# A change to a kernel

A Trainium2 kernel in raw Bass. Each change is traced through the code before it is run; then its result is given, and at the end why.

## The inputs

From the reference program:

~~~python
D_MODEL = 1024
BATCH = 1
SEQ = 2048
DEPTH = 1
DEC_BATCH = 8
DEC_SEQ = 8
PAST_LEN = 8192
PAGE_SIZE = 128
MIX_WIDTH = D_MODEL
ATT_WIDTH = MIX_WIDTH // 2
HEAD_DIM = 64
N_HEADS = ATT_WIDTH // HEAD_DIM
POOL_WIDTH = MIX_WIDTH - ATT_WIDTH
POOL_WINDOWS = (2, 4, 8, 16)
N_POOL_GROUPS = len(POOL_WINDOWS)
POOL_GROUP_DIM = POOL_WIDTH // N_POOL_GROUPS
MAX_WINDOW = max(POOL_WINDOWS)
IN_WIDTH = 3 * ATT_WIDTH + N_HEADS + POOL_WIDTH
D_FF = ((8 * D_MODEL // 3 + 127) // 128) * 128
CONV_WIDTH = 3
Q_BLOCK = 128
LN_EPS = 1e-5
ATTN_SCALE = HEAD_DIM ** -0.5
ALPHA = (2 * DEPTH) ** 0.25
BETA = (8 * DEPTH) ** -0.25
FORGET_BIAS_MIN = 3.0
FORGET_BIAS_MAX = 10.0
FORGET_W_SCALE = 0.1
NEG_INF = -1e30
kernel_name = "hymba_fox_pool_convffn_step"
~~~

The reference program's inputs, by name, type and shape:

~~~text
x_prompt: float32 [1, 2048, 1024]
x_sample: float32 [8, 8, 1024]
cache_k: float32 [1, 640, 128, 8, 64]
cache_v: float32 [1, 640, 128, 8, 64]
cache_logf: float32 [1, 640, 128, 8]
state_pool: float32 [1, 8, 15, 512]
state_conv: float32 [1, 8, 2, 5632]
page_table: int32 [8, 64]
w_in: float32 [1, 1024, 2056]
b_f: float32 [1, 8]
w_pool: float32 [1, 4, 128, 128]
pool_scale: float32 [1, 512]
w_out: float32 [1, 1024, 1024]
ln1_g: float32 [1, 1024]
ln1_b: float32 [1, 1024]
w_up: float32 [1, 1024, 5632]
b_up: float32 [1, 5632]
w_conv: float32 [1, 3, 5632]
b_conv: float32 [1, 5632]
w_down: float32 [1, 2816, 1024]
ln2_g: float32 [1, 1024]
ln2_b: float32 [1, 1024]
~~~

## The kernel

This version passes the check below. Parts that the changes do not touch are left out, as marked.

~~~python
from contextlib import ExitStack
import numpy as np
import concourse.bass as bass
from concourse import mybir
F32 = mybir.dt.float32
BF16 = mybir.dt.bfloat16
F32R = mybir.dt.float32r
I32 = mybir.dt.int32
ALU = mybir.AluOpType
ACT = mybir.ActivationFunctionType
AXX = mybir.AxisListType.X
P = 128
D = 1024
DC = D // P
SEQ = 2048
NB, NT = 8, 8
S = NB * NT
# ... lines 18 to 25 left out
FF = 2816
FC = FF // P
# ... lines 28 to 30 left out
TILES = SEQ // P
# ... lines 32 to 35 left out
TB = 512
BLOCKS = SEQ // TB
ds = bass.ds
# ... lines 39 to 53 left out
class Link:
    def __init__(self, eng, sem):
        self.eng, self.sem, self.base, self.n = eng, sem, 0, 0
    def __call__(self, ins):
        self.n += 1
        ins.then_inc(self.sem, 1)
        self.eng.wait_ge(self.sem, self.base + self.n)
    def enter(self, base):
        self.base, self.n = base, 0
def stage_project(nc, io, sc, persist):
# ... lines 64 to 67 left out
    with ExitStack() as ctx:
# ... lines 69 to 88 left out
        stored = [m.sem("stored0"), m.sem("stored1")]
# ... lines 90 to 95 left out
        def _(sp):
# ... lines 97 to 102 left out
            def load(t, buf):
                sp.wait_ge(x_read, t - 1)
                sp.dma_start(xin[:, buf, :], io["x_prompt"][0, ds(t * P, P), :]).then_inc(x_in[buf], 16)
# ... lines 106 to 125 left out
            for par in range(2):
                sp.wait_ge(stored[par], 48 * (TILES // 2))
        @block.tensor
        def _(pe):
# ... lines 130 to 159 left out
            pe.wait_ge(w_in, 16 * (1 + DC))
# ... lines 161 to 182 left out
        def _(act):
            def x_out(t, par):
                act.wait_ge(x_read, t + 1)
                nc.scalar.copy(xT[:, par, 0:4, :], ps_x[:, 0, :].rearrange("p (c t) -> p c t", c=4)).then_inc(xT_act, 1)
            def groups(i, par, dst):
                for g in range(NG):
                    n = NG * par + g
                    if n % 2 == 0:
                        act.wait_ge(proj[0], NG * i + n // 2 + 1)
                        nc.scalar.copy(dst[:, GO[g]:GO[g] + GC[g]], ps_p[:, 0, 0:GC[g]]).then_inc(prow_act, 1)
            def store(t, i, par):
                row = prow[:, par, :]
                act.wait_ge(prow_act, NG * i + (3 if par == 0 else 5))
                act.wait_ge(prow_dve, NG * i + (2 if par == 0 else 5))
                act.dma_start(io["k_prompt"][ds(t * P, P), :], row[:, AW:2 * AW]).then_inc(stored[par], 16)
                act.dma_start(io["v_prompt"][ds(t * P, P), :], row[:, 2 * AW:3 * AW]).then_inc(stored[par], 16)
                act.wait_ge(trq, t + 1)
                act.wait_ge(trk, t + 1)
                act.dma_start(sc["qkT"][:, :, ds(t * P, P)].rearrange("a p t -> p a t"),
                              qkT[:, par, :, :]).then_inc(stored[par], 16)
            x_out(0, 0)
            with act.Fori(0, TILES // 2) as i:
                for par in range(2):
                    t = 2 * i + par
                    act.wait_ge(stored[par], 48 * i)
# ... lines 208 to 218 left out
        def _(dve):
# ... lines 220 to 224 left out
            def groups(i, par, dst):
                for g in range(NG):
                    n = NG * par + g
                    if n % 2 == 1:
                        dve.wait_ge(proj[1], NG * i + n // 2 + 1)
                        nc.vector.tensor_copy(dst[:, GO[g]:GO[g] + GC[g]], ps_p[:, 1, 0:GC[g]]).then_inc(prow_dve, 1)
            x_out(0, 0)
            with dve.Fori(0, TILES // 2) as i:
                for par in range(2):
                    t = 2 * i + par
                    dve.wait_ge(stored[par], 48 * i)
# ... lines 236 to 271 left out
def stage_gates_pool(nc, io, sc, persist):
    with ExitStack() as ctx:
# ... lines 274 to 280 left out
        before = m.sb("before", [P, P])
# ... lines 282 to 304 left out
        stored = m.sem("stored")
# ... lines 306 to 310 left out
        def _(sp):
# ... lines 312 to 320 left out
            sp.dma_start(sc["aug"][:, 1, :], onerow[:, :]).then_inc(stored, 16)
            sp.dma_start(sc["aug"][:, 2, :], onerow[:, :]).then_inc(stored, 16)
            sp.wait_ge(lf_ready, 1)
            lfv = lf[:, :].rearrange("p (t h) -> p t h", h=H)
            sp.dma_start(io["logf_prompt"].rearrange("(t p) h -> p t h", p=P), lfv[:, 0:TILES, :]).then_inc(stored, 16)
            sp.dma_start(io["logf_sample"], lfv[0:S, TILES, :]).then_inc(stored, 16)
            sp.wait_ge(cs_ready, 2)
            sp.dma_start(sc["aug"][:, 0, :].rearrange("h (t p) -> t h p", p=P), cs[:, 0, :]).then_inc(stored, 16)
            sp.dma_start(sc["aug"][:, 3, :].rearrange("h (t p) -> t h p", p=P), cs[:, 1, :]).then_inc(stored, 16)
            sp.dma_start(sc["negc_s"], css[:, :]).then_inc(stored, 16)
# ... lines 331 to 335 left out
            sp.wait_ge(stored, 16 * 7)
# ... lines 337 to 339 left out
        def _(dve):
            link = Link(dve, chain)
# ... lines 342 to 351 left out
            nc.vector.scalar_tensor_tensor(lf[:, :], f, 0.0, lp[:, :], ALU.min, ALU.subtract).then_inc(lf_ready, 1)
# ... lines 353 to 359 left out
            for g in range(G):
# ... lines 361 to 365 left out
                for k in range(g + 1):
                    sh = 1 << k
                    dst, dsts = (wa, sa) if k % 2 == 0 else (wb, sb_)
# ... lines 369 to 376 left out
                nc.vector.scalar_tensor_tensor(
                    pooled[:, g % 2, SEQ:].rearrange("p (b t) -> p b t", b=NB), srcs[:, :, MAXW - 1:],
                    0.5 ** (g + 1), uTs[:, g, :, MAXW - 1:], ALU.mult, ALU.subtract).then_inc(pooled_ready, 1)
# ... lines 380 to 409 left out
def stage_attention(nc, io, sc, persist):
# ... lines 411 to 416 left out
    def blocks(n, j):
        return min(4, order[n][1] + 1 - 4 * j)
    with ExitStack() as ctx:
# ... lines 420 to 424 left out
        row = m.sb("row", [P, 2, SEQ])
# ... lines 426 to 438 left out
        stored = [m.sem("stored0"), m.sem("stored1")]
# ... lines 440 to 508 left out
        def _(dve):
            link = Link(dve, chain)
            NL = 2 * NR
            def copy_logits(i, n):
# ... lines 513 to 521 left out
                link(nc.vector.reduce_max(top[:, k:k + 1], mx[:, k, 0:parts[n]], AXX))
                nc.vector.tensor_scalar(nbias[:, k:k + 1], top[:, k:k + 1], -SCALE, None, ALU.mult)\
                    .then_inc(max_ready, 1)
            with dve.Fori(0, H // 2) as i:
                link.enter(NL * i)
                copy_logits(i, 0)
                for n in range(NR):
# ... lines 529 to 531 left out
                    for j in range(parts[n]):
                        c, w = first[n] + j, blocks(n, j) * P
# ... lines 534 to 538 left out
                    link(nc.vector.reciprocal(rec[:, k:k + 1], total[:, k:k + 1]))
                    if n in (0, TILES):
                        dve.wait_ge(stored[par], 16 * i)
# ... lines 542 to 545 left out
        def _(act):
            def store(i, par):
                act.wait_ge(o_out, NR * i + TILES * (par + 1))
                act.dma_start(sc["att"].rearrange("(t p) (h d) -> p h t d", p=P, d=HD)[:, ds(2 * i + par, 1), :, :],
                              oh[:, par, :, :].unsqueeze(1)).then_inc(stored[par], 16)
            with act.Fori(0, H // 2) as i:
                for n in range(NR):
                    k, w = n % 2, (order[n][1] + 1) * P
                    act.wait_ge(max_ready, NR * i + n + 1)
                    nc.scalar.activation(row[:, k, 0:w], row[:, k, 0:w], ACT.Exp, bias=nbias[:, k:k + 1],
                                         scale=SCALE, accum_out=total[:, k:k + 1]).then_inc(exp_done, 1)
                    if n == TILES + 2:
                        store(i, 0)
                store(i, 1)
            for par in range(2):
                act.wait_ge(stored[par], 16 * H // 2)
class Norm:
    def __init__(self, nc, m, gain, shift):
# ... lines 564 to 568 left out
        self.scaled, self.normed, self.gained = m.sem("scaled"), m.sem("normed"), m.sem("gained")
    STEPS = 7
    def vector(self, dve, link, r, n, k, rows):
        nc, mv = self.nc, self.mv
        for h in range(2):
            nc.vector.bn_stats(self.stats[0:rows, h, :], r[:, h * 512:(h + 1) * 512]) if h == 0 else \
                link(nc.vector.bn_stats(self.stats[0:rows, h, :], r[:, h * 512:(h + 1) * 512]))
        nc.vector.memset(self.spare[0:rows, :], 0.0)
        link(nc.vector.bn_aggr(mv[0:rows, k, :], self.stats[0:rows, :, :].rearrange("p a b -> p (a b)")))
        var, root, inv, t1 = (x[0:rows, k:k + 1] for x in (self.var, self.root, self.inv, self.t1))
        nc.vector.tensor_scalar(var, mv[0:rows, k, 1:2], EPS, None, ALU.add).then_inc(self.var_ready, 1)
        dve.wait_ge(self.root_ready, n + 1)
        link(nc.vector.reciprocal(inv, root))
        link(nc.vector.tensor_tensor(t1, inv, inv, ALU.mult))
        link(nc.vector.tensor_tensor(t1, t1, var, ALU.mult))
        link(nc.vector.tensor_scalar(t1, t1, -0.5, 1.5, ALU.mult, ALU.add))
        link(nc.vector.tensor_tensor(inv, inv, t1, ALU.mult))
        nc.vector.tensor_scalar(r, r, mv[0:rows, k, 0:1], inv, ALU.subtract, ALU.mult).then_inc(self.normed, 1)
    def scalar(self, act, n, k, rows):
        act.wait_ge(self.var_ready, n + 1)
        self.nc.scalar.activation(self.root[0:rows, k:k + 1], self.var[0:rows, k:k + 1], ACT.Sqrt)\
            .then_inc(self.root_ready, 1)
    def pool(self, pool, r, n, rows):
        pool.wait_ge(self.normed, n + 1)
        self.nc.gpsimd.tensor_tensor(r, r, self.gain[0:rows, :], ALU.mult).then_inc(self.scaled, 1)
        pool.wait_ge(self.scaled, n + 1)
        self.nc.gpsimd.tensor_tensor(r, r, self.shift[0:rows, :], ALU.add).then_inc(self.gained, 1)
def stage_mix(nc, io, sc, persist, sample):
    tag, rows, tiles, xsrc = ("Ds", S, 1, "x_sample") if sample else ("Dp", P, TILES, "x_prompt")
    with ExitStack() as ctx:
        m = Mem(nc, ctx, tag)
        ident = persist["ident"]
        w = m.sb("w", [P, DC, D])
        gain, shift = m.sb("gain", [P, D]), m.sb("shift", [P, D])
        norm = Norm(nc, m, gain, shift)
        att = m.sb("att", [P, 2, AW])
        xin = m.sb("xin", [P, 2, D])
        eT = m.sb("eT", [P, 2, DC, P])
        r = m.sb("r", [P, 2, D])
        rT = m.sb("rT", [P, 2, DC, P])
# ... lines 609 to 616 left out
        y_done, y_read, x_read = m.sem("y_done"), m.sem("y_read"), m.sem("x_read")
        rT_done, rT_copied = m.sem("rT_done"), m.sem("rT_copied")
        stored = [m.sem("stored0"), m.sem("stored1")]
        chain = m.sem("chain")
        def schedule(fori, step, last):
            step(0, 0, 0, False)
            if tiles > 1:
                with fori(0, tiles // 2 - 1) as i:
                    step(2 * i + 1, i, 1, True)
                    step(2 * i + 2, i + 1, 0, True)
                step(tiles - 1, tiles // 2 - 1, 1, True)
            last(tiles - 1, (tiles - 1) // 2, (tiles - 1) % 2)
        block = ctx.enter_context(nc.Block())
        @block.sync
        def _(sp):
            for c in range(DC):
# ... lines 633 to 635 left out
            def load_x(t, par):
                src = io[xsrc].rearrange("b t d -> (b t) d")
                sp.dma_start(xin[0:rows, par, :], src if sample else src[ds(t * P, P), :]).then_inc(x_in[par], 16)
            def load_att(t, par):
                if not sample:
                    sp.dma_start(att[:, par, :], sc["att"][ds(t * P, P), :]).then_inc(a_in[par], 16)
            def load_pool(t, par):
                tile = TILES if sample else t
                sp.dma_start(eT[:, par, AC:DC, 0:rows], sc["poolT"][ds(tile, 1), :, :, 0:rows]
                             .rearrange("n p g t -> (n p) g t")).then_inc(p_in[par], 16)
            for t in range(min(2, tiles)):
                load_att(t, t)
                load_x(t, t)
                load_pool(t, t)
            if tiles > 1:
                with sp.Fori(1, tiles // 2) as i:
                    for par in range(2):
# ... lines 653 to 657 left out
                        sp.wait_ge(y_read, t - 1)
                        load_x(t, par)
        @block.tensor
        def _(pe):
            pe.wait_ge(w_in, 16 * DC)
            def normed_transposes(t, par):
                pe.wait_ge(norm.gained, t + 1)
                pe.wait_ge(rT_copied, t)
                for c in range(DC):
                    last = nc.tensor.transpose(ps_r[:, c // 4, (c % 4) * P:(c % 4) * P + rows],
                                               r[0:rows, par, c * P:(c + 1) * P], ident[0:rows, 0:rows])
# ... lines 669 to 675 left out
            def step(t, i, par, previous):
                pe.wait_ge(p_in[par], 16 * i + 16)
                pe.wait_ge(a_copied, t + 1)
                if not isinstance(t, int) or t >= 2:
                    pe.wait_ge(y_read, t - 1)
                for h in range(2):
                    for c in range(DC):
                        last = nc.tensor.matmul(ps_y[0:rows, par, h, :], eT[:, par, c, 0:rows],
                                                w[:, c, h * 512:(h + 1) * 512], start=c == 0, stop=c == DC - 1)
                last.then_inc(y_done, 1)
                if not isinstance(t, int) or t < tiles - 1:
# ... lines 687 to 689 left out
            if not sample:
                att_transposes(0, 0, 0)
            schedule(pe.Fori, step, lambda t, i, par: normed_transposes(t, par))
        @block.vector
        def _(dve):
            link = Link(dve, chain)
            def step(t, i, par, previous):
                link.enter(norm.STEPS * t)
                dve.wait_ge(x_in[par], 16 * i + 16)
                dve.wait_ge(y_done, t + 1)
                dve.wait_ge(stored[par], 32 * i)
                row = r[0:rows, par, :]
                for h in range(2):
                    last = nc.vector.scalar_tensor_tensor(row[:, h * 512:(h + 1) * 512], xin[0:rows, par, h * 512:(h + 1) * 512],
                                                          ALPHA, ps_y[0:rows, par, h, :], ALU.mult, ALU.add)
                last.then_inc(y_read, 1)
                dve.wait_ge(y_read, t + 1)
                norm.vector(dve, link, row, t, par, rows)
            schedule(dve.Fori, step, lambda t, i, par: None)
        @block.gpsimd
        def _(pool):
            pool.wait_ge(g_in, 32)
            schedule(pool.Fori, lambda t, i, par, previous: norm.pool(pool, r[0:rows, par, :], t, rows),
                     lambda t, i, par: None)
        @block.scalar
        def _(act):
            def finish(t, i, par):
                act.wait_ge(rT_done, t + 1)
                act.wait_ge(stored[par], 32 * i)
                for h in range(2):
                    last = nc.scalar.copy(rT[:, par, 4 * h:4 * h + 4, 0:rows],
                                          ps_r[:, h, :].rearrange("p (c t) -> p c t", c=4)[:, :, 0:rows])
                last.then_inc(rT_copied, 1)
                act.wait_ge(rT_copied, t + 1)
                row, tile = (SEQ, TILES) if sample else (t * P, t)
                act.dma_start(sc["x1"][ds(row, rows), :], r[0:rows, par, :]).then_inc(stored[par], 16)
                act.dma_start(sc["x1T"][ds(tile, 1), :, :, 0:rows].rearrange("n p c t -> (n p) c t"),
                              rT[:, par, :, 0:rows]).then_inc(stored[par], 16)
            def att_out(t, par):
                act.wait_ge(a_done, t + 1)
                nc.scalar.copy(eT[:, par, 0:AC, :], ps_a[:, :].rearrange("p (c t) -> p c t", c=AC)).then_inc(a_copied, 1)
            def step(t, i, par, previous):
                if not isinstance(t, int) or t < tiles - 1:
                    att_out(t + 1, 1 - par)
                norm.scalar(act, t, par, rows)
                if previous:
                    finish(t - 1, i if par else i - 1, 1 - par)
            if sample:
                nc.scalar.copy(eT[:, 0, 0:AC, 0:rows], persist["attT_s"][:, :, :]).then_inc(a_copied, 1)
            else:
                att_out(0, 0)
            schedule(act.Fori, step, finish)
            for par in range(min(2, tiles)):
                act.wait_ge(stored[par], 32 * ((tiles + 1) // 2))
def stage_prepare(nc, io, sc, persist):
    with ExitStack() as ctx:
# ... lines 746 to 776 left out
        stored, q_stored = m.sem("stored"), m.sem("q_stored")
# ... lines 778 to 780 left out
        def _(sp):
            for dst, name in ((sel[:, :, :], "c_seln"), (nmask[:, :], "c_nmask"), (rowmask[:, :], "c_rowmask"),
                              (later[:, :], "c_later"), (latep[:, :], "c_latep"), (ids[:, :], "page_rows")):
                sp.dma_start(dst, io[name]).then_inc(cin, 16)
# ... lines 785 to 794 left out
            with sp.Fori(0, NB // 2) as i:
                sp.wait_ge(wT_ready, i + 1)
                sp.dma_start(sc["wT"][ds(i, 1), :, :].rearrange("a p c -> (a p) c"), wT[:, :]).then_inc(stored, 16)
            sp.wait_ge(stored, 16 * NB // 2)
# ... lines 799 to 809 left out
        def _(dve):
            link = Link(dve, chain)
# ... lines 812 to 822 left out
            for b in range(4):
                for g in range(2):
                    part = slice(b * 32, (b + 1) * 32)
                    last = nc.vector.tensor_copy(
                        qbd[part, 4 * g:4 * g + 4, :, b, :].rearrange("p s f q -> p f s q"),
                        qT[part, g, :, :].rearrange("p f (s q) -> p f s q", s=4))
# ... lines 829 to 834 left out
            for i in range(NB // 2):
# ... lines 836 to 838 left out
                link(nc.vector.reduce_sum(tot[:, :], lin[:, i % 2, :].rearrange("p (t h) -> p h t", h=H), AXX))
# ... lines 840 to 847 left out
                if i:
                    dve.wait_ge(stored, 16 * i)
# ... lines 850 to 857 left out
        def _(pe):
# ... lines 859 to 861 left out
            for g in range(2):
                for st in range(2):
# ... lines 864 to 866 left out
                    for half in range(2):
                        for hs in range(4):
                            f = 2 * (4 * st + hs) + half
                            last = nc.tensor.matmul(out[32 * hs:32 * hs + 32, :], qT[0:32, g, f, :], kT[:, g, f, :],
                                                    start=False, stop=half == 1, skip_group_check=True)
# ... lines 872 to 890 left out
class Decode:
# ... lines 892 to 895 left out
        self.nc, self.io, self.sc, self.persist = nc, io, sc, persist
# ... lines 897 to 912 left out
        sem = m.sem
# ... lines 914 to 923 left out
    def consts(self, sp):
        for dst, name in ((self.sel[:, :, :], "c_sel"), (self.lsel[:, :, :], "c_lsel"), (self.osel[:, :, :], "c_osel"),
                          (self.ids[:, :], "page_ids")):
            sp.dma_start(dst, self.io[name]).then_inc(self.cin, 16)
    def load_seq(self, sp, s, i2, sp_):
# ... lines 929 to 931 left out
        sp.dma_start(self.qbd[:, sp_, :, :], self.sc["qbd"][ds(s, 1), :, :].rearrange("a p (f c) -> (a p) f c", f=16))\
            .then_inc(self.seq_in[sp_], 16)
        sp.dma_start(self.vnew[:, sp_, :], self.sc["vgrp"][ds(s, 1), :, :].rearrange("a t c -> (a t) c"))\
            .then_inc(self.seq_in[sp_], 16)
        sp.dma_start(self.wT[:, sp_, :], self.sc["wT"][ds(i2, 1), :, sp_ * 2048:(sp_ + 1) * 2048]
                     .rearrange("a p c -> (a p) c")).then_inc(self.seq_in[sp_], 16)
    def load_k(self, sp, s, u, buf):
        n = self.UN * s + u
        _, pages = self.nc.values_load_multi_w_load_instructions(
            self.ids[0:1, ds(4 * n, 4)], engines=(mybir.EngineType.SP,), min_val=0, max_val=NPOOL - 1)
        sp.wait_ge(self.k_turned, n + 1)
        for j in range(4):
            sp.dma_start(self.kin[:, buf, j, :], self.io["cache_k"][ds(pages[j], 1), :, :].rearrange("a t c -> (a t) c"))\
                .then_inc(self.k_in[buf], 16)
    def load_v(self, sp, s, u, buf):
        n = self.UN * s + u
        _, pages = self.nc.values_load_multi_w_load_instructions(
            self.ids[0:1, ds(4 * n, 4)], engines=(mybir.EngineType.SP,), min_val=0, max_val=NPOOL - 1)
        sp.wait_ge(self.pv_done, self.PARTS * s + u)
        for j in range(4):
            sp.dma_start(self.vin[32 * j:32 * j + 32, buf, :, :],
                         self.io["cache_v"][ds(pages[j], 1), :, :].rearrange("a (b t) c -> (a t) b c", b=4))\
# ... lines 954 to 974 left out
    def maximum(self, dve, s, sp_):
        nc, lg = self.nc, self.logits
        dve.wait_ge(self.exp_done, self.PARTS * s)
        nc.vector.tensor_copy(lg[:, sp_, :, NPG * 32:], self.persist["snew"][:, ds(s, 1), :, :]
# ... lines 979 to 998 left out
    def finish_dve(self, dve, s, sp_):
# ... lines 1000 to 1008 left out
        for hh in range(2):
            part = slice(64 * hh, 64 * hh + 64)
            last = nc.vector.tensor_copy(self.persist["attT_s"][part, :, ds(NT * s, NT)],
                                         self.ps_t[part, 2 * P + 16:2 * P + 80].rearrange("p (c e) -> p c e", c=AC)
                                         [:, :, NT * hh:NT * hh + NT])
        last.then_inc(self.out_dve, 1)
    def exp(self, act, s, u, par, sp_):
# ... lines 1016 to 1018 left out
        for st in range(2):
            last = self.nc.scalar.activation(self.ecur[:, par, st, :], self.logits[:, sp_, st, ds(u * P, P)], ACT.Exp,
                                             bias=self.nbias[:, sp_, st:st + 1], scale=SCALE,
                                             accum_out=self.sums[:, sp_, st, ds(u + 1, 1)])
# ... lines 1023 to 1033 left out
    def copy_s(self, act, s, u, par, sp_):
# ... lines 1035 to 1037 left out
        self.nc.scalar.copy(self.logits[:, sp_, :, ds(u * P, P)],
# ... lines 1039 to 1041 left out
    def qk(self, pe, s, u, par, sp_):
# ... lines 1043 to 1045 left out
        for st in range(2):
            out = self.ps_s[:, par, st * P:(st + 1) * P]
            nc.tensor.matmul(out, self.sel[:, st, :], self.wT[:, sp_, ds(u * P, P)], start=True, stop=False,
                             skip_group_check=True)
            for half in range(2):
                for hs in range(4):
                    f = 2 * (4 * st + hs) + half
                    last = nc.tensor.matmul(out[32 * hs:32 * hs + 32, :], self.qbd[:, sp_, f, :], self.kt[:, par, f, :],
                                            start=False, stop=half == 1, skip_group_check=True)
# ... lines 1055 to 1062 left out
    def pv(self, pe, s, u, turn, buf, par):
# ... lines 1064 to 1066 left out
        for b in range(4):
            for st in range(2):
                row = 64 * st + 32 * (b % 2)
                last = nc.tensor.matmul(self.ps_o[row:row + 32, 0:2 * P], self.pt[:, par, st, b, :],
# ... lines 1071 to 1108 left out
def stage_decode(nc, io, sc, persist):
    with ExitStack() as ctx:
# ... lines 1111 to 1134 left out
        def _(sp):
# ... lines 1136 to 1140 left out
            def v_step(half, s, u, turn, buf, par, sp_):
                if half == 1:
# ... lines 1143 to 1146 left out
            run(sp.Fori, k_step, v_step, boundary)
        @block.vector
        def _(dve):
# ... lines 1150 to 1153 left out
            def v_step(half, s, u, turn, buf, par, sp_):
                if half == 1:
# ... lines 1156 to 1162 left out
            run(dve.Fori, lambda s, u, turn, buf, par, sp_: d.turn_k(dve, s, u, turn, buf, par), v_step, boundary)
        @block.scalar
        def _(act):
            def v_step(half, s, u, turn, buf, par, sp_):
                if half == 0:
# ... lines 1168 to 1171 left out
            run(act.Fori, lambda s, u, turn, buf, par, sp_: d.copy_s(act, s, u, par, sp_), v_step, boundary)
        @block.tensor
        def _(pe):
# ... lines 1175 to 1177 left out
            def v_step(half, s, u, turn, buf, par, sp_):
                if half == 0:
# ... lines 1180 to 1186 left out
                    d.maximum_pe(pe, s)
                    if not isinstance(s, int) or s + 1 < NB:
                        d.seq_ready(pe, s + 1, i2 + sp_, 1 - sp_)
                    d.new_tokens_pe(pe, s, sp_)
            run(pe.Fori, lambda s, u, turn, buf, par, sp_: d.qk(pe, s, u, par, sp_), v_step, boundary)
def stage_ffn(nc, io, sc, persist, sample):
    tag, seqs, T, blocks, tiles, rows, y = ("Fs", NB, NT, 1, 1, S, "y_sample") if sample else \
        ("Fp", 1, TB, BLOCKS, TB // P, P, "y_prompt")
    N = seqs * T
    NP = max(N, P)
    state = "conv_sample" if sample else "conv_prompt"
    sweeps = 1 if sample else 2
# ... lines 1199 to 1205 stand in the diff
        norm = Norm(nc, m, gain, shift)
        x_hi, x_lo = m.sb("x_hi", [P, DC, N], F32R), m.sb("x_lo", [P, DC, N], F32R)
        r = m.sb("r", [P, ST, D])
        raw = m.sb("raw", [P, RAW, D])
        w_hi, w_lo = m.sb("w_hi", [P, 2, D], F32R), m.sb("w_lo", [P, 2, D], F32R)
        coef = m.sb("coef", [P, 2, 2, 5])
        h = m.sb("h", [P, 2, 2, seqs, 2 + T])
        cv = m.sb("cv", [P, 2, 2, N])
        g_hi, g_lo = m.sb("g_hi", [P, FC, NP], F32R), m.sb("g_lo", [P, FC, NP], F32R)
        hist = m.sb("hist", [P, FC, 2, seqs, 2])
        zero, spare = m.sb("zero", [P, 1]), m.sb("spare", [P, 1])
        ps_u = m.ps("u", [P, 2, 2, 512])
        ps_y = m.ps("y", [P, 2, 2, 512])
        g_in, x_in, r_in, s_in = m.sem("g_in"), m.sem("x_in"), m.sem("r_in"), m.sem("s_in")
        raw_in = [m.sem(f"raw_in{i}") for i in range(RAW)]
        coef_in = [m.sem("coef_in0"), m.sem("coef_in1")]
        lo_done, w_used, up_out, conv_read, tails = (m.sem(n) for n in ("lo_done", "w_used", "up_out", "conv_read", "tails"))
        hi_done, x_hi_done, x_lo_done = m.sem("hi_done"), m.sem("x_hi_done"), m.sem("x_lo_done")
        halos, gate_ready, gelu_done = m.sem("halos"), m.sem("gate_ready"), m.sem("gelu_done")
        prod_ready, g_hi_done, g_lo_done = m.sem("prod_ready"), m.sem("g_hi_done"), m.sem("g_lo_done")
# ... lines 1226 to 1236 stand in the diff
                    body(2 * j + par, FC * b + (2 * j + par), UNITS * b + (4 * j + 2 * par), j, par)
        block = ctx.enter_context(nc.Block())
        @block.sync
        def _(sp):
            sp.dma_start(gain[:, :], io["ln2_g"].partition_broadcast(P).rearrange("p a d -> p (a d)")).then_inc(g_in, 16)
            sp.dma_start(shift[:, :], io["ln2_b"].partition_broadcast(P).rearrange("p a d -> p (a d)")).then_inc(g_in, 16)
            if sample:
                sp.dma_start(hist[:, :, :, :, :], io["state_conv_t"]).then_inc(s_in, 16)
            def load_up(f, gv, unit, q):
                sp.wait_ge(lo_done, unit + 1)
                sp.dma_start(raw[:, q, :], io["w_up_t"][ds(f, 1), :, gv, :, :].rearrange("f p c k -> (f p) (c k)"))\
                    .then_inc(raw_in[q], 16)
            def load_down(f, unit, q):
                sp.wait_ge(lo_done, unit + 1)
# ... lines 1251 to 1262 stand in the diff
                                 .rearrange("f p g k -> (f p) g k")).then_inc(coef_in[par], 16)
                    for gv in range(2):
                        q = (2 * (1 - par) + gv) % RAW
                        load_up(f + 1, gv, unit + 2 + gv, q)
                with sp.Fori(0, FC // 2 - 1) as j:
                    for par in range(2):
                        chunk(2 * j + par, FC * b + (2 * j + par), UNITS * b + (4 * j + 2 * par), j, par)
                chunk(FC - 2, FC * b + FC - 2, UNITS * b + UP - 4, FC // 2 - 1, 0)
                sp.wait_ge(conv_read, FC * b + FC)
# ... lines 1272 to 1277 stand in the diff
                        for i in range(ST):
                            src = sc["x1"][SEQ:SEQ + S, :] if sample else sc["x1"][ds(TB * b + (ST * w + i) * P, P), :]
                            sp.dma_start(r[0:rows, i, :], src).then_inc(r_in, 16)
                for gv in range(2):
                    load_up(0, gv, UNITS * b + UNITS + gv, gv)
            over_blocks(sp, body)
            sp.wait_ge(tails, 2 + FC * blocks)
            sp.dma_start(io[state], hist[:, :, :, :, :]).then_inc(state_out, 16)
            sp.wait_ge(state_out, 16)
            sp.wait_ge(stored, 16 * tiles * blocks)
        @block.tensor
        def _(pe):
            def product(out, a_hi, a_lo, b_hi, b_lo, first, last):
# ... lines 1291 to 1300 stand in the diff
                        for c in range(DC):
                            cols = slice(c * P, (c + 1) * P)
                            last = product(ps_u[:, par, gv, 0:N], w_hi[:, gv, cols], w_lo[:, gv, cols],
                                           x_hi[:, c, :], x_lo[:, c, :], c == 0, c == DC - 1)
                        last.then_inc(w_used, 1)
                over_chunks(pe, b, chunk)
                for w in range(sweeps):
                    for f in range(FC):
                        unit = UNITS * b + (UP + w * FC + f)
                        s = (w * FC + f) % 2
                        pe.wait_ge(lo_done, unit + (RAW + 1))
                        if w == 0:
                            pe.wait_ge(g_lo_done, FC * b + f + 1)
# ... lines 1314 to 1321 stand in the diff
                        last.then_inc(w_used, 1)
            if sample:
                pe.wait_ge(padded, 2)
            over_blocks(pe, body)
        @block.scalar
        def _(act):
            def hi(unit, q, s, turn):
                act.wait_ge(raw_in[q], 16 * turn + 16)
                act.wait_ge(w_used, unit + 1)
                nc.scalar.copy(w_hi[:, s, :], raw[:, q, :]).then_inc(hi_done, 1)
# ... lines 1332 to 1341 stand in the diff
                    act.wait_ge(coef_in[par], 16 * (FC // 2 * b + j) + 16)
                    for gv in range(2):
                        act.wait_ge(w_used, unit + (2 + gv + 1))
                        nc.scalar.activation(h[:, par, gv, :, 2:2 + T], ps_u[:, par, gv, 0:N].rearrange("p (s t) -> p s t", s=seqs),
                                             ACT.Identity, bias=coef[:, par, gv, 0:1]).then_inc(up_out, 1)
                        ahead = 2 * par + gv + 2
                        per = 1 if RAW == 4 else 2
                        hi(unit + (2 + gv), ahead % RAW, gv, TURNS * b + per * j + ahead // RAW)
                    act.wait_ge(gate_ready, n + 1)
                    nc.scalar.activation(cv[:, par, 0, :], cv[:, par, 0, :], ACT.Gelu_apprx_tanh).then_inc(gelu_done, 1)
# ... lines 1352 to 1404 stand in the diff
                            if tap == 0:
# ... lines 1406 to 1415 stand in the diff
                    nc.vector.tensor_tensor(cv[:, par, 0, :], cv[:, par, 0, :], cv[:, par, 1, :], ALU.mult).then_inc(prod_ready, 1)
                over_chunks(dve, b, chunk)
                def residual(w):
                    done = sweeps * b + (w + 1)
                    dve.wait_ge(r_in, 16 * ST * done)
                    dve.wait_ge(w_used, 2 + UNITS * b + UP + (w + 1) * FC)
                    for i in range(ST):
                        for half in range(2):
# ... lines 1424 to 1430 stand in the diff
                    norm.vector(dve, norm_link, r[0:rows, i, :], n, i, rows)
                for k in range(sweeps * FC):
                    if k == FC:
                        residual(0)
# ... lines 1435 to 1440 stand in the diff
            over_blocks(dve, body)
        @block.gpsimd
        def _(pool):
            if sample:
                pool.wait_ge(s_in, 16)
            else:
                nc.gpsimd.memset(hist[:, :, :, :, :], 0.0).then_inc(hist_ready, 1)
                pool.wait_ge(hist_ready, 1)
            pool.wait_ge(g_in, 32)
# ... lines 1450 to 1456 stand in the diff
                    pool.wait_ge(conv_read, n + 1)
                    pool.wait_ge(tails, n + 2)
                    absorb()
                    nc.gpsimd.tensor_copy(h[:, par, :, :, 0:2], kept).then_inc(halos, 1)
                    pool.wait_ge(halos, n + 1)
                    pool.wait_ge(up_out, 4 + 2 * n + 2)
                    absorb()
                    nc.gpsimd.tensor_copy(kept, h[:, par, :, :, T:T + 2]).then_inc(tails, 1)
                    pool.wait_ge(tails, 2 + n + 1)
                    pool.wait_ge(prod_ready, n + 1)
                    absorb()
                    part_hi = g_hi[:, ds(f, 1), 0:N].rearrange("p a n -> p (a n)")
                    nc.gpsimd.tensor_copy(part_hi, cv[:, par, 0, :]).then_inc(g_hi_done, 1)
                    pool.wait_ge(g_hi_done, n + 1)
                    absorb()
# ... lines 1472 to 1480 stand in the diff
    c = {}
    f = np.float32
    c["c_ident"] = np.eye(P, dtype=f)
    c["c_upto"] = (r[:, None] <= r[None, :]).astype(f)
    c["c_before"] = ((r[:, None] % H == r[None, :] % H) & (r[:, None] // H < r[None, :] // H)).astype(f)
    q = np.arange(S)
    c["c_uptos"] = ((q[:, None] // NT == q[None, :] // NT) & (q[:, None] <= q[None, :])).astype(f)
    t = np.arange(MAXW)
    wins = 2 ** (np.arange(G) + 1)
    c["c_cnt"] = np.broadcast_to(wins[:, None] / np.minimum(t[None, :] + 1, wins[:, None]), (P, G, MAXW)).astype(f).copy()
    c["c_later"] = (r[:, None] > r[None, :]).astype(f)
    c["c_latep"] = ((r[:, None] // NPG == r[None, :] // NPG) & (r[:, None] > r[None, :])).astype(f)
# ... lines 1493 to 1508 left out
def lay_out_ffn(a):
    f32 = np.ascontiguousarray
    cols = np.stack([a["b_up"][0]] + [a["w_conv"][0, j] for j in range(3)] + [a["b_conv"][0]])
    return {"w_up_t": f32(a["w_up"][0].reshape(DC, P, 2, FC, P).transpose(3, 1, 2, 0, 4)),
            "coef_t": f32(cols.reshape(5, 2, FC, P).transpose(2, 3, 1, 0)),
            "state_conv_t": f32(a["state_conv"][0].reshape(NB, 2, 2, FC, P).transpose(4, 3, 2, 0, 1))}
# ... lines 1515 to 1541 left out
OUTPUTS = {"y_prompt": (SEQ, D), "y_sample": (S, D), "k_prompt": (SEQ, AW), "v_prompt": (SEQ, AW),
           "logf_prompt": (SEQ, H), "pool_prompt": (MAXW - 1, PW), "conv_prompt": (P, FC, 2, 1, 2),
           "k_sample": (S, AW), "v_sample": (S, AW), "logf_sample": (S, H),
           "pool_sample": (NB, MAXW - 1, PW), "conv_sample": (P, FC, 2, NB, 2)}
SCRATCH = {"qkT": (2 * AC, P, SEQ), "q_s": (S, AW), "aug": (H, 4, SEQ), "negc_s": (S, H),
           "poolT": (TILES + 1, P, G, P), "att": (SEQ, AW), "x1": (SEQ + S, D), "x1T": (TILES + 1, P, DC, P),
# ... lines 1548 to 1564 left out
    io = {name: nc.dram_tensor(name, x.shape, mybir.dt.from_np(x.dtype), kind="ExternalInput").ap()
          for name, x in arrays.items()}
# ... lines 1567 to 1578 left out
~~~

## The check

Each version is built for the chip and then run in the instruction-level simulator with its race detector on. The run must end, and the outputs must be finite and agree with the reference within bounds. A version can fail by a data race, a semaphore race, a deadlock, NaN or inf, wrong values, a read of memory that it has not written, or a refusal by the build. The simulator fills memory that was never written with NaN and refuses most reads of bytes that still belong to an earlier tile. The race detector takes semaphore waits and drains, with what follows from them, as order. Queue order serves between TensorE's matmuls and transposes, except in the row-tile case below; on another engine it does not order a compute instruction's write after an earlier compute instruction's read, whatever the distance. It also counts as data races, when nothing orders them, two engines on one PSUM bank and 32-partition quadrant, reads included; two matmuls from different row tiles of one tiling mode into one bank and quadrant; and two Pool instructions in which different Q7 cores both read or both write the same 16 partitions, the cores being counted from each operand's start partition. A wait on an engine's compute instruction covers its earlier compute instructions. Most reads of SBUF or PSUM bytes last written under another tensor's name are refused, padding included.

## Change 1, to the kernel above

~~~diff
--- before.py
+++ after.py
@@ -1199,7 +1199,8 @@
     ST = min(2, tiles)
     UP, UNITS = 2 * FC, 2 * FC + sweeps * FC
     RAW = 4 if UNITS % 4 == 0 else 2
-    NORM_AT, STORE_AT = (FC + 1, FC + 4), FC + 8
+    NORM_AT = (FC + 1, FC + 4)
+    X_LOAD_AT, X_SPLIT_AT = 7, (13, 15, 17, 19)
     with ExitStack() as ctx:
         m = Mem(nc, ctx, tag)
         gain, shift = m.sb("gain", [P, D]), m.sb("shift", [P, D])
@@ -1226,11 +1227,10 @@
         y_read, stored, chain, norm_chain = m.sem("y_read"), m.sem("stored"), m.sem("chain"), m.sem("norm_chain")
         hist_ready, state_out, padded = m.sem("hist_ready"), m.sem("state_out"), m.sem("padded")
         def over_blocks(eng, body):
-            if blocks == 1:
-                body(0)
-            else:
-                with eng.Fori(0, blocks) as b:
-                    body(b)
+            if blocks > 1:
+                with eng.Fori(0, blocks - 1) as b:
+                    body(b, True)
+            body(blocks - 1, False)
         def over_chunks(eng, b, body):
             with eng.Fori(0, FC // 2) as j:
                 for par in range(2):
@@ -1251,12 +1251,13 @@
                 sp.dma_start(raw[:, q, :], io["w_down"][0, f * P:(f + 1) * P, :]).then_inc(raw_in[q], 16)
             for gv in range(2):
                 load_up(0, gv, gv, gv)
-            def body(b):
-                sp.wait_ge(w_used, 2 + UNITS * b)
+            def load_x(b):
                 for k in range(tiles):
                     tile = TILES if sample else tiles * b + k
                     sp.dma_start(x_lo[:, :, k * P:k * P + rows].bitcast(F32), sc["x1T"][ds(tile, 1), :, :, 0:rows]
                                  .rearrange("n p c t -> (n p) c t")).then_inc(x_in, 16)
+            load_x(0)
+            def body(b, more):
                 def chunk(f, n, unit, j, par):
                     sp.wait_ge(conv_read, n + 1)
                     sp.dma_start(coef[:, par, :, :], io["coef_t"][ds(f, 1), :, :, :]
@@ -1272,6 +1273,9 @@
                 sp.dma_start(coef[:, 1, :, :], io["coef_t"][FC - 1]).then_inc(coef_in[1], 16)
                 for k in range(sweeps * FC):
                     load_down(k % FC, UNITS * b + UP + k, (UP + k) % RAW)
+                    if more and k == X_LOAD_AT:
+                        sp.wait_ge(w_used, 2 + UNITS * b + UP)
+                        load_x(b + 1)
                     if k % FC == FC // 2:
                         w = k // FC
                         sp.wait_ge(stored, 16 * ST * (sweeps * b + w))
@@ -1291,10 +1295,9 @@
                 nc.tensor.matmul(out, a_hi, b_hi, start=first, stop=False)
                 nc.tensor.matmul(out, a_hi, b_lo, start=False, stop=False)
                 return nc.tensor.matmul(out, a_lo, b_hi, start=False, stop=last)
-            def body(b):
+            def body(b, more):
                 def chunk(f, n, unit, j, par):
                     pe.wait_ge(x_lo_done, DC // 2 * (b + 1))
-                    pe.wait_ge(y_read, 2 * tiles * b)
                     for gv in range(2):
                         pe.wait_ge(lo_done, unit + (RAW + gv + 1))
                         pe.wait_ge(up_out, 2 * n + gv + 1)
@@ -1314,8 +1317,8 @@
                         for i in range(ST):
                             k = ST * w + i
                             for half in range(2):
-                                if f == 0 and w == 1:
-                                    pe.wait_ge(y_read, 2 * tiles * b + 2 * i + half + 1)
+                                if f == 0:
+                                    pe.wait_ge(y_read, 4 + 2 * tiles * b + 4 * (w - 1) + 2 * i + half + 1)
                                 cols, toks = slice(half * 512, (half + 1) * 512), slice(k * P, (k + 1) * P)
                                 last = product(ps_y[:, i, half, :], g_hi[:, f, toks], g_lo[:, f, toks],
                                                w_hi[:, s, cols], w_lo[:, s, cols], f == 0, f == FC - 1)
@@ -1332,10 +1335,12 @@
             TURNS = UNITS // RAW
             for gv in range(2):
                 hi(gv, gv, gv, 0)
-            def body(b):
+            def round_x(b, c):
                 act.wait_ge(x_in, 16 * tiles * (b + 1))
-                for c in range(0, DC, 2):
-                    nc.scalar.copy(x_hi[:, c:c + 2, :], x_lo[:, c:c + 2, :].bitcast(F32)).then_inc(x_hi_done, 1)
+                nc.scalar.copy(x_hi[:, c:c + 2, :], x_lo[:, c:c + 2, :].bitcast(F32)).then_inc(x_hi_done, 1)
+            for c in range(0, DC, 2):
+                round_x(0, c)
+            def body(b, more):
                 def chunk(f, n, unit, j, par):
                     act.wait_ge(conv_read, n + 1)
                     act.wait_ge(tails, n + 1)
@@ -1352,53 +1357,48 @@
                 over_chunks(act, b, chunk)
                 def root(w, i):
                     norm.scalar(act, tiles * b + (ST * w + i), i, rows)
-                def store(w):
-                    for i in range(ST):
-                        k = ST * w + i
-                        act.wait_ge(norm.gained, tiles * b + k + 1)
-                        dst = io[y] if sample else io[y][ds(TB * b + k * P, P), :]
-                        act.dma_start(dst, r[0:rows, i, :]).then_inc(stored, 16)
                 for k in range(sweeps * FC):
                     ahead = UP + k + 2
                     hi(UNITS * b + ahead, ahead % RAW, k % 2, TURNS * b + ahead // RAW)
                     if k in NORM_AT:
                         root(0, NORM_AT.index(k))
-                    if k == STORE_AT:
-                        store(0)
+                    if more and k in X_SPLIT_AT:
+                        round_x(b + 1, 2 * X_SPLIT_AT.index(k))
                 for i in range(ST):
                     root(sweeps - 1, i)
-                store(sweeps - 1)
             over_blocks(act, body)
         @block.vector
         def _(dve):
             link, norm_link = Link(dve, chain), Link(dve, norm_chain)
-            for sem, n in ((lo_done, RAW), (w_used, 2), (up_out, 4), (conv_read, 2), (tails, 2)):
+            for sem, n in ((lo_done, RAW), (w_used, 2), (up_out, 4), (conv_read, 2), (y_read, 4), (tails, 2)):
                 nc.vector.memset(zero[:, :], 0.0).then_inc(sem, n)
                 dve.wait_ge(sem, n)
             if sample:
                 nc.vector.memset(g_hi[:, :, N:NP].bitcast(F32), 0.0).then_inc(padded, 1)
                 nc.vector.memset(g_lo[:, :, N:NP].bitcast(F32), 0.0).then_inc(padded, 1)
-            STEPS = 2
+            STEPS = 4
             def lo(unit, q, s):
                 dve.wait_ge(hi_done, unit + 1)
                 nc.vector.tensor_tensor(w_lo[:, s, :], raw[:, q, :], w_hi[:, s, :].bitcast(F32), ALU.subtract).then_inc(lo_done, 1)
             for gv in range(2):
                 lo(gv, gv, gv)
-            def body(b):
-                for c in range(0, DC, 2):
-                    dve.wait_ge(x_hi_done, DC // 2 * b + c // 2 + 1)
-                    part = x_lo[:, c:c + 2, :]
-                    nc.vector.tensor_tensor(part, part.bitcast(F32), x_hi[:, c:c + 2, :].bitcast(F32), ALU.subtract)\
-                        .then_inc(x_lo_done, 1)
+            def rest_of_x(b, c):
+                dve.wait_ge(x_hi_done, DC // 2 * b + c // 2 + 1)
+                part = x_lo[:, c:c + 2, :]
+                nc.vector.tensor_tensor(part, part.bitcast(F32), x_hi[:, c:c + 2, :].bitcast(F32), ALU.subtract)\
+                    .then_inc(x_lo_done, 1)
+            for c in range(0, DC, 2):
+                rest_of_x(0, c)
+            def body(b, more):
                 def chunk(f, n, unit, j, par):
+                    link.enter(STEPS * n)
                     for gv in range(2):
                         lo(unit + (2 + gv), (2 * par + gv + 2) % RAW, gv)
-                    link.enter(STEPS * n)
-                    dve.wait_ge(up_out, 4 + 2 * n + 2)
-                    dve.wait_ge(halos, n + 1)
-                    dve.wait_ge(g_lo_done, n)
-                    for tap in range(3):
-                        for gv in range(2):
+                        dve.wait_ge(up_out, 4 + 2 * n + gv + 1)
+                        if gv == 0:
+                            dve.wait_ge(halos, n + 1)
+                            dve.wait_ge(g_lo_done, n)
+                        for tap in range(3):
                             src = h[:, par, gv, :, tap:tap + T]
                             dst = cv[:, par, gv, :].rearrange("p (s t) -> p s t", s=seqs)
                             w = coef[:, par, gv, 1 + tap:2 + tap]
@@ -1406,10 +1406,10 @@
                                 last = nc.vector.tensor_scalar(dst, src, w, coef[:, par, gv, 4:5], ALU.mult, ALU.add)
                             else:
                                 last = nc.vector.scalar_tensor_tensor(dst, src, w, dst, ALU.mult, ALU.add)
-                            if tap == 2 and gv == 0:
-                                last.then_inc(gate_ready, 1)
-                        if tap < 2:
-                            link(last)
+                            if tap < 2:
+                                link(last)
+                        if gv == 0:
+                            last.then_inc(gate_ready, 1)
                     last.then_inc(conv_read, 1)
                     dve.wait_ge(conv_read, 2 + n + 1)
                     dve.wait_ge(gelu_done, n + 1)
@@ -1424,7 +1424,7 @@
                             part = r[0:rows, i, half * 512:(half + 1) * 512]
                             nc.vector.scalar_tensor_tensor(part, part, ALPHA, ps_y[0:rows, i, half, :],
                                                            ALU.mult, ALU.add).then_inc(y_read, 1)
-                    dve.wait_ge(y_read, 2 * ST * done)
+                    dve.wait_ge(y_read, 4 + 2 * ST * done)
                 def rows_normed(w, i):
                     n = tiles * b + (ST * w + i)
                     norm_link.enter(norm.STEPS * n)
@@ -1435,6 +1435,8 @@
                     lo(UNITS * b + (UP + k + 2), (UP + k + 2) % RAW, k % 2)
                     if k in NORM_AT:
                         rows_normed(0, NORM_AT.index(k))
+                    if more and k in X_SPLIT_AT:
+                        rest_of_x(b + 1, 2 * X_SPLIT_AT.index(k))
                 residual(sweeps - 1)
                 for i in range(ST):
                     rows_normed(sweeps - 1, i)
@@ -1450,7 +1452,7 @@
             pool.wait_ge(tails, 2)
             def absorb():
                 nc.gpsimd.tensor_tensor(spare[:, :], zero[:, :], zero[:, :], ALU.add)
-            def body(b):
+            def body(b, more):
                 def chunk(f, n, unit, j, par):
                     kept = hist[:, ds(f, 1), :, :, :].rearrange("p a g s t -> p (a g) s t")
                     pool.wait_ge(g_lo_done, n)
@@ -1472,9 +1474,11 @@
                     nc.gpsimd.tensor_tensor(g_lo[:, ds(f, 1), 0:N].rearrange("p a n -> p (a n)"), cv[:, par, 0, :],
                                             part_hi.bitcast(F32), ALU.subtract).then_inc(g_lo_done, 1)
                 over_chunks(pool, b, chunk)
-                for w in range(sweeps):
-                    for i in range(ST):
-                        norm.pool(pool, r[0:rows, i, :], tiles * b + (ST * w + i), rows)
+                for k in range(tiles):
+                    row = r[0:rows, k % ST, :]
+                    norm.pool(pool, row, tiles * b + k, rows)
+                    pool.wait_ge(norm.gained, tiles * b + k + 1)
+                    pool.dma_start(io[y] if sample else io[y][ds(TB * b + k * P, P), :], row).then_inc(stored, 16)
             over_blocks(pool, body)
 def constants():
     r = np.arange(P)
~~~

### Trace

1. Hunks in order.
- Constants: `STORE_AT` is gone; `X_LOAD_AT = 7` and `X_SPLIT_AT = (13, 15, 17, 19)` are new.
- `over_blocks`: blocks 0..blocks-2 run in a Fori with `more=True`; the last is peeled with an integer `b` and `more=False`.
- SP: `load_x(0)` is hoisted without a wait, and `load_x(b + 1)` runs at k == 7 (x_lo, x_in, w_used).
- PE: the chunk wait on y_read is removed, and each f == 0 down product waits on y_read with base 4 (ps_y).
- ACT: rounding of x becomes `round_x`, moved into the down loop (x_hi, x_hi_done); the stores are removed.
- DVE: y_read is primed with 4, STEPS is 4, `rest_of_x` moves (x_lo, x_lo_done), the convolution runs gv-outer (cv, h, chain, gate_ready), and the residual wait has base 4.
- Pool: the y stores are issued here (r, stored, gained).

2. Constants. Prompt: blocks 4, tiles 4, ST 2, sweeps 2, UP 44, UNITS 88, RAW 4. Sample: blocks 1, tiles 1, ST 1, sweeps 1, UNITS 66, RAW 2. The Fori covers b = 0..2, then body(3, False); the sample runs body(0, False). All five bodies take `(b, more)`. Every count is formed from b, so an integer b gives the same numbers.

3. Does y_read still count correctly? PE waits for `4 + 2 * tiles * b + 4 * (w - 1) + 2 * i + half + 1`. At b=0, w=0 the values are 1..4, met by the primer. At b=0, w=1 they are 5..8, which are exactly the four increments of residual(0). At b=1, w=0 they are 9..12, the increments of residual(1) in block 0. At b=3, w=0 they are 25..28, and 4 + 24 = 28 stands after three blocks. Sample: 1 and 2. DVE waits `4 + 2 * ST * done`: 8, 12, and 36 at the end; sample 6. Each (i, half) is 2 KiB, one ps_y bank, so each bank is rewritten only after its own read has finished.

4. With the chunk wait gone, PE starts the up products of b+1 while DVE may still read ps_y. They write ps_u, four other banks, guarded by `up_out, 2 * n + gv + 1`. Could g_hi or g_lo be overwritten while PE still reads them for block b? Pool writes g only after prod_ready from DVE's chunk of b+1. Before that chunk DVE passes residual(1), whose wait is `w_used` 2 + 88b + 88, meaning every down product finished. That line closes it.

5. x_lo reload. SP at k=7 waits w_used 2 + 88b + 44: all up units of block b complete, so the last PE readers of x_hi and x_lo are done. PE had waited x_lo_done 4(b+1), which covers the DVE and ACT accesses of block b. ACT at k=13 waits x_in 64(b+2) with all four DMAs of that load counted in full; a later load needs the next block's w_used, so no foreign increment can fill the count. x_hi is written after x_in, so PE's reads are covered through SP's wait. DVE waits x_hi_done 4(b+1) + c/2 + 1 and then writes x_lo over a part ACT has read. c = 0, 2, 4, 6 matches the four split places. Block 0 is split before its body, and nothing earlier in this stage uses those bytes.

6. Can step 5 deadlock? `load_down` at k=7, unit 51, waits lo_done 52, so lo of unit 47 is done, which needed w_used 48; the w_used 46 wait is already met. ACT at k=13 needs only SP past k=7, and SP's load 13 and beyond depend on lo of four units earlier. DVE at 13 needs ACT at 13, where ACT waits on x_in alone. No cycle. The removed SP wait `w_used, 2 + UNITS * b` protected only x_lo; coef keeps its conv_read wait and raw its lo_done wait.

7. Convolution. Links per chunk: two gv times taps 0 and 1, four, equal to STEPS; chunk n waits 4n+1..4n+4. `link.enter` now precedes lo, which uses no link. Each tap that reads dst follows a wait on its writer. gv=0 reads h[par, 0] after up_out 4+2n+1 (its own activation) and halos n+1. ACT may be writing h[par, 1] then, disjoint bytes. cv[par, 0] and cv[par, 1] were last read at n-2 by Pool and by DVE's product; `g_lo_done, n` covers both, since Pool had waited prod_ready.

8. gate_ready now comes before gv=1's taps. Gelu then touches cv[par, 0] while DVE writes cv[par, 1]: disjoint. conv_read sits on gv=1 tap 2 and covers gv=0's earlier reads, so ACT's rewrite of h and SP's coef reload remain guarded. The coef bytes are visible at gv=0 because ACT waited coef_in before its first activation. The final product waits conv_read 2+n+1 and gelu_done n+1.

9. Could lo(unit+3) between the halves hang? It needs hi_done unit+4, from ACT after w_used unit+4, from PE's gv=1 product, which needs lo of unit+1 from the previous chunk and up_out 2n+2 from chunk n-2. Neither depends on this convolution. ACT reaches the gate_ready wait after both hi calls, and DVE can finish gv=0 meanwhile.

10. Pool stores. After `norm.pool`, Pool waits gained for tile k and issues the DMA; the wait makes r final, and the Trainium skill's DMA page says an issuing-side semaphore wait supplies that order. DMA from the Pool queue is legal for SBUF to DRAM with no cast. Slots k % 2 = 0, 1, 0, 1. SP reloads r at k=11 after stored 64b and at k=33 after 64b+32. At 33 only tiles 0 and 1 of the block can be in flight, since tile 2 needs this reload, so the count is full and exact. Final wait 256 = 16 × 16; sample 16.

11. Do removed ACT waits on gained leave root or var open? ACT rewrites root[k] after var_ready of n+2, posted by DVE after its old reciprocal completed through link. DVE rewrites var after having waited root_ready. Both close. Pool issuing tile 2 waits for DVE's last rows, which need r_in from SP at 33, which needs tiles 0 and 1 stored: normed at DVE k=23 and 26, before SP can reach 33 (it needs lo of k=29). No cycle.

12. Priming order: y_read's primer precedes that of tails, so Pool's first read of zero comes after the last memset of it.

13. The riskiest new access is the x_lo and x_hi refill during the down phase; `sp.wait_ge(w_used, 2 + UNITS * b + UP)` closes it. No fault was found in order, counts or bytes, so a pass is expected. The residue is in unprinted builder behaviour, such as register use in the Pool stores.

Verdict before the run: it passes the check (chance of passing: 85 in 100).

### Result

The version passed the check.

## Why change 1 passed

A near version failed with a data race:

~~~text
RaceCondition: Single-core race (core 0)
READ(Fp_zero) without proper synchronization with prior op WRITE(Fp_zero) which is DVE instruction #1928, but this READ is only synchronized with DVE instructions through #1927.
Prior Instruction I-12056 : DVE Memset out=[dt.float32@Fp_zero_set:[[1, 128], [1, 1]]] mode=Const constant=0  update:S[Fp_y_read]+=4
Current Instruction I-12884 :  PL TensorTensor wait:S[Fp_tails]>=R[Pool_tmp_12881] out=[dt.float32@Fp_spare_set:[[1, 128], [1, 1]]] in=[dt.float32@Fp_zero_set:[[1, 128], [1, 1]], dt.float32@Fp_zero_set:[[1, 128], [1, 1]]] op=AluOpType.add 
~~~

From that version to this one:

~~~diff
--- before.py
+++ after.py
@@ -1371,5 +1371,5 @@
         def _(dve):
             link, norm_link = Link(dve, chain), Link(dve, norm_chain)
-            for sem, n in ((lo_done, RAW), (w_used, 2), (up_out, 4), (conv_read, 2), (tails, 2), (y_read, 4)):
+            for sem, n in ((lo_done, RAW), (w_used, 2), (up_out, 4), (conv_read, 2), (y_read, 4), (tails, 2)):
                 nc.vector.memset(zero[:, :], 0.0).then_inc(sem, n)
                 dve.wait_ge(sem, n)
~~~

The place where one moved entry breaks the kernel is the priming loop. Each pass rewrites `zero` with `nc.vector.memset(zero[:, :], 0.0).then_inc(sem, n)`. Pool reads `zero` in `absorb()`, and its gate for these writes is `pool.wait_ge(tails, 2)`. This version keeps `(tails, 2)` last, so the wait covers the `y_read` memset and all earlier ones. The rule is the check's: a wait on an engine's compute instruction covers its earlier compute instructions, not later ones.

The near version put `(y_read, 4)` after `(tails, 2)`. Its message names that pair: the `S[Fp_y_read]+=4` memset is DVE #1928, while the Pool TensorTensor that reads `Fp_zero` is ordered only through #1927, by count the `tails` memset. Every memset writes 0.0, so the overlap would probably not change a value on a chip; not run.

The larger moves hold too. x_lo is refilled only after `sp.wait_ge(w_used, 2 + UNITS * b + UP)`, when all 44 up units of the block are finished. ps_y is rewritten bank by bank under the `y_read` wait, whose base of 4 matches the primer: 1..4, then 5..8, then 9..12. Each Pool store follows its own `norm.gained` wait.

The trace in hindsight. The trace closed the decisive place in step 12, "y_read's primer precedes that of tails", which is exactly the order the near version reverses. It gave that place one line and named the x_lo and x_hi refill as riskiest in step 13; both are closed by printed lines. Recounting gives the same numbers: y_read 25..28 at b=3, w=0; w_used 46 against 48; stored 256; STEPS 4. Step 6 leaves waits out. At k=13 ACT runs `hi` before `round_x`, so it also waits on `raw_in` for SP's load 15 and on `w_used`, not on x_in alone. Of DVE's work in the down loop, those waits need only lo of down units 13 and earlier, which DVE issues by its k=11, so "No cycle" stands. Step 13 left a doubt about register use in the Pool stores; the build and run of this version settle it for the checker. Nothing about the chip was run.

To carry over. When a priming loop rewrites one shared scratch tile for each semaphore, check that a semaphore newly added to it comes before the one that another engine waits on before reading that tile.
